# A change to a kernel

A Trainium2 kernel in raw Bass. Each change is traced through the code before it is run; then its result is given, and at the end why.

## The inputs

From the reference program:

~~~python
D_MODEL = 1024
BATCH = 1
SEQ = 128
DEPTH = 1
DEC_BATCH = 1
DEC_SEQ = 128
PAST_LEN = 128
GRID_W = 64
POOL_WIDTH = 512
POOL_GROUPS = 4
POOL_GROUP_DIM = POOL_WIDTH // POOL_GROUPS
POOL_WINDOWS = (2, 4, 8, 16)
RWKV_WIDTH = 512
RWKV_HEAD_SIZE = 64
RWKV_HEADS = RWKV_WIDTH // RWKV_HEAD_SIZE
DECAY_LORA = 64
AAA_LORA = 64
GATE_LORA = 128
N_EXPERTS = 32
TOP_K = 4
D_FF = 1024
SWIGLU_ALPHA = 1.702
SWIGLU_LIMIT = 7.0
RMS_EPS = 1e-6
GN_EPS = 1e-5 * RWKV_HEAD_SIZE
N_MOD = 6
OFF_R = POOL_WIDTH
OFF_MERGE = OFF_R + 3 * RWKV_WIDTH + 2 * DECAY_LORA + 2 * AAA_LORA + GATE_LORA
IN_COLS = OFF_MERGE + 2 * D_MODEL
SHIFT_COLS = OFF_MERGE - OFF_R
kernel_name = "pool_birwkv7_moe_prefix_dit"
~~~

The reference program's inputs, by name, type and shape:

~~~text
x_prompt: float32 [1, 128, 1024]
x_sample: float32 [1, 128, 1024]
state_fwd: float32 [1, 1, 8, 64, 64]
state_bwd: float32 [1, 1, 8, 64, 64]
c: float32 [1, 1024]
c_ctx: float32 [1024]
w_mod: float32 [1, 1024, 6144]
b_mod: float32 [1, 6144]
norm_mix_w: float32 [1, 1024]
w_in: float32 [1, 1024, 4480]
b_merge: float32 [1, 2048]
pool_w: float32 [1, 4, 128, 128]
pool_scale: float32 [1, 512]
w_pool_out: float32 [1, 512, 1024]
shift_mu: float32 [1, 1920]
decay_w0: float32 [1, 2, 512]
decay_w2: float32 [1, 2, 64, 512]
iclr_a0: float32 [1, 2, 512]
iclr_a2: float32 [1, 2, 64, 512]
gate_w2: float32 [1, 128, 512]
k_k: float32 [1, 512]
k_a: float32 [1, 512]
r_k: float32 [1, 8, 64]
ln_x_w: float32 [1, 512]
ln_x_b: float32 [1, 512]
w_rwkv_out: float32 [1, 512, 1024]
w_o: float32 [1, 1024, 1024]
norm_ffn_w: float32 [1, 1024]
router_w: float32 [1, 1024, 32]
router_b: float32 [1, 32]
expert_w_gu: float32 [1, 32, 1024, 2048]
expert_b_gu: float32 [1, 32, 2048]
expert_w_down: float32 [1, 32, 1024, 1024]
expert_b_down: float32 [1, 32, 1024]
norm_final_w: float32 [1024]
~~~

## The kernel

This version passes the check below. Parts that the changes do not touch are left out, as marked.

~~~python
import concourse.bass as bass
from concourse import mybir
from contextlib import ExitStack
F32 = mybir.dt.float32
I32 = mybir.dt.int32
U32 = mybir.dt.uint32
ALU = mybir.AluOpType
ACT = mybir.ActivationFunctionType
AX = mybir.AxisListType
P = 128
D = 1024
T = 128
NS = 2
TT = NS * T
KT = D // P
POOLW = 512
RW = 512
# ... lines 18 to 21 left out
RTILES = RCOLS // P
OFF_M = POOLW + RCOLS
WINDOWS = (2, 4, 8, 16)
NE = 32
FF = 1024
SLOTS = 64
# ... lines 28 to 86 left out
CHUNKS, AT = front_chunks()
# ... lines 88 to 96 left out
def trunk_kernel(nc, A, O, scratch):
    ctx = ExitStack()
    sems = {}
    def S(name):
        if name not in sems:
            sems[name] = ctx.enter_context(nc.semaphore(name))
        return sems[name]
    def sb(name, shape, dt=F32):
        return ctx.enter_context(nc.sbuf_tensor(name, shape, dt))
    ring = sb("ring", [P, RING, CW])
    ident = sb("ident", [P, P])
    ones = sb("ones", [P, P])
    upp = sb("upp", [P, P])
    mqr = sb("mqr", [P, 2, 2, P])
# ... lines 111 to 124 left out
    rows_a = sb("rows_a", [96, P])
# ... lines 126 to 128 left out
    cpad = sb("cpad", [P, KT, 32])
    csig = sb("csig", [P, NS, KT])
    mu = sb("mu", [P, 7, RTILES])
    kam = sb("kam", [P, NT])
    hsum = sb("hsum", [P, NT, 8])
    epsr = sb("epsr", [P, 1])
    epsg = sb("epsg", [P, 1])
# ... lines 136 to 143 stand in the diff
    pr = sb("pr", [P, RTILES, TT])
    raw = sb("raw", [P, 4, TT])
    kk = sb("kk", [P, NT, TT])
    qr = sb("qr", [P, 2, NS, NT, 2, T])
    bt = sb("bt", [P, 2, NS, NT, T])
    kt_ = sb("kt_", [P, 2, NS, NT, T])
    vt = sb("vt", [P, NS, RW])
# ... lines 151 to 153 left out
    gate = sb("gate", [P, NT, TT])
    corr = sb("corr", [P, NT, TT])
# ... lines 156 to 183 left out
    mt6 = hnT[:].rearrange("p k t -> p (k t)").rearrange("p (s d i t) -> p s d i t", s=NS, d=2, i=2 * NT)
    s0p = hnT[:, 0:4, :].rearrange("p k t -> p (k t)").rearrange("p (i h v) -> p i h v", i=2 * NT, h=2)
# ... lines 186 to 191 left out
    xn = ring[:, 8, :].rearrange("p (s c) -> p s c", s=NS)
    junk = ring[:, 9, :].rearrange("p (s c) -> p s c", s=NS)
    bfin = raw[:].rearrange("p c t -> p (c t)").rearrange("p (d q t) -> p d q t", d=2, q=NT)
    bkt = pr[:, 0:8, :].rearrange("p c t -> p (c t)").rearrange("p (j d c) -> p j d c", j=2, d=2)
# ... lines 196 to 207 stand in the diff
    bdn = area[0:2 * NE, 512:1024]
    rtw = sb("rtw", [P, KT, NE])
    rtb = sb("rtb", [NE, 1])
    wbuf = area[:, 3072:4096]
    xg = gate[:].rearrange("p c t -> p (c t)")[:, 0:512].rearrange("p (k h s) -> p k h s", k=4, h=2)
    xgt = raw[:].rearrange("p c t -> p (c t)")[:, 0:512]
    quad = sb("quad", [P, NE])
    gsb = gate[:].rearrange("p c t -> p (c t)")[:, 512:1024]
    sgb = corr[:].rearrange("p c t -> p (c t)")[:, 0:512]
    lcb = corr[:].rearrange("p c t -> p (c t)")[:, 512:1024]
# ... lines 218 to 220 left out
    pwt = kk[:].rearrange("p c t -> p (c t)")[:, 512:768].rearrange("p (i t) -> p i t", i=NS)
    p2 = vt[:, 0, 0:256].rearrange("p (i s) -> p i s", i=NS)
    pw = vt[:, 0, 256:512].rearrange("p (i s) -> p i s", i=NS)
    sele = vt[:, 1, 0:SLOTS]
    lg = sb("lg", [P, NS, NE])
    top8 = sb("top8", [P, NS, 8])
    idx8 = sb("idx8", [P, NS, 8], U32)
    idxf = sb("idxf", [P, NS, 8])
    tw = sb("tw", [P, NS, 4])
    twn = sb("twn", [P, NS, 4])
    sel = sb("sel", [P, NS, NE])
# ... lines 232 to 238 stand in the diff
    cnt = sb("cnt", [NE, 8])
    fl = sb("fl", [NE, 3])
    posc = sb("posc", [NE, 3])
# ... lines 242 to 246 left out
    banks = [ctx.enter_context(nc.psum_tensor(f"bank{i}", [P, 512], F32)) for i in range(8)]
    def ring_in(c):
        n = CHUNKS[c][2]
        rt = min(KT, CW // n)
        return ring[:, slot_of(c), 0:rt * n].rearrange("p (k n) -> p k n", k=rt)
    def arrived(eng, c):
        eng.wait_ge(S(f"slot{slot_of(c)}_full"), 16 * USE[c])
    rwv = {n: A[n] for n in ("w_in", "w_mod", "w_pool_out", "w_rwkv_out", "w_o")}
    def unit_bank(u):
        return banks[2 + u % 2][:, 0:TT]
    MODA_BANK = (5, 7)
    CUM_BANK = (4, 5, 6, 7, 4, 5, 4, 5)
    U_BANK = ((4, 5), (6, 7), (4, 5), (6, 7))
# ... lines 260 to 266 stand in the diff
    def _(sp):
        sp.dma_start(x[:, 0, :], A["x_prompt"][0]).then_inc(S("x_in"), 16)
        sp.dma_start(x[:, 1, :], A["x_sample"][0]).then_inc(S("x_in"), 16)
# ... lines 270 to 273 left out
        rows(rows_a, 0, r128(A["c_ctx"]), 8, "rows_a_in")
        rows(rows_a, 8, r128(A["c"][0]), 8, "rows_a_in")
        rows(rows_a, 16, r128(A["b_mod"][0]), 48, "rows_a_in")
        rows(rows_a, 64, r128(A["norm_mix_w"][0]), 8, "rows_a_in")
        rows(rows_a, 72, r128(A["norm_ffn_w"][0]), 8, "rows_a_in")
        rows(rows_a, 80, r128(A["b_merge"][0]), 16, "rows_a_in")
        def chunk(c):
# ... lines 281 to 283 left out
            sp.dma_start(ring_in(c), src).then_inc(S(f"slot{slot_of(c)}_full"), 16)
# ... lines 285 to 302 left out
        for d in range(2):
            sp.dma_start(w2[d][d * HS:(d + 1) * HS, :], A["decay_w2"][0, d]).then_inc(S("lora_in"), 16)
            sp.dma_start(a2[d][d * HS:(d + 1) * HS, :], A["iclr_a2"][0, d]).then_inc(S("lora_in"), 16)
        next_chunk(AT["R", 7])
        sp.dma_start(w0row, A["decay_w0"].to_broadcast([P, 2, RW])).then_inc(S("lora_in"), 16)
        sp.dma_start(gw2, A["gate_w2"][0]).then_inc(S("lora_in"), 16)
        for c in range(AT["R", 7] + 1, AT["R", 3] + 1):
            next_chunk(c)
        for d, n in enumerate(("state_fwd", "state_bwd")):
            for q in range(NT):
                sp.dma_start(s0raw[:, d, q, :].rearrange("v (h k) -> v h k", h=2),
                             A[n][0, 0, 2 * q:2 * q + 2].rearrange("h v k -> v h k")).then_inc(S("state_in"), 16)
        for c in range(AT["R", 3] + 1, AT["M", 0]):
            next_chunk(c)
        sp.dma_start(poolw[:], A["pool_w"][0].rearrange("g c d -> c g d")).then_inc(S("poolw_in"), 16)
        for c in range(AT["M", 0], AT["PO", 0]):
            next_chunk(c)
        sp.dma_start(rtw[:], A["router_w"][0].rearrange("(k p) e -> p k e", p=P)).then_inc(S("router_in"), 16)
        sp.dma_start(rtb[:], A["router_b"].rearrange("o e -> e o")).then_inc(S("router_in"), 16)
# ... lines 322 to 342 left out
        sp.wait_ge(S("rout_used"), KT)
# ... lines 344 to 360 left out
    def _(pool):
        g = nc.gpsimd
        n = [0]
        def step(ins):
            n[0] += 1
            ins.then_inc(S("pool_step"), 1)
            pool.wait_ge(S("pool_step"), n[0])
        def signal(ins, name, count):
            ins.then_inc(S(name), 1)
            pool.wait_ge(S(name), count)
# ... lines 371 to 427 left out
        pool.wait_ge(S("front_mm"), AFTER["rk"])
# ... lines 429 to 434 left out
        signal(g.memset(ring[:, 4:6, :], 0.0), "yz_ready", 2)
        pool.wait_ge(S("grow_ready"), 1)
        pool.dma_start(scratch.rearrange("g s (k p) -> (g s k) p", p=P), grow).then_inc(S("gates_out"), 16)
        pool.wait_ge(S("gates_out"), 16)
        pool.wait_ge(S("x6_mm"), 2)
        step(g.memset(s0p, 0.0))
        for h in range(2):
# ... lines 442 to 460 stand in the diff
        tr = nc.tensor.transpose
        pe.wait_ge(S("consts_ready"), IDENT)
        pe.wait_ge(S("rows_a_in"), 96)
        tr(banks[0][:, 0:96], rows_a[:], ident[0:96, 0:96]).then_inc(S("front_mm"), 1)
        for s in range(NS):
            pe.wait_ge(S("xn_ready"), s + 1)
            for k in range(KT):
                b = banks[1 + k // 2]
                last = tr(b[:, (k % 2) * TT + s * T:(k % 2) * TT + (s + 1) * T], xn[:, s, k * P:(k + 1) * P], ident[:])
        last.then_inc(S("front_mm"), 1)
        def mod_rows(kind, b, out, done):
# ... lines 472 to 495 left out
        tr(banks[0][:, 128:183], rows_b[:], ident[0:55, 0:55]).then_inc(S("front_mm"), 1)
# ... lines 497 to 517 left out
        for _ in range(2):
            mm(banks[5][:, :], ones[:], mqr[:].rearrange("p d k t -> p (d k t)"), start=True, stop=True)
        mm(banks[5][:, :], ones[:], pband[:].rearrange("p g t -> p (g t)"), start=True, stop=True).then_inc(S("front_mm"), 1)
# ... lines 521 to 536 left out
        def decay_mm():
# ... lines 538 to 540 left out
            for d in range(2):
                for s in range(NS):
                    mm(banks[4 + 2 * d + s][:, :], pr[:, 12, s * T:(s + 1) * T], w2[d], start=True, stop=True).then_inc(S("z_done"), 1)
# ... lines 544 to 765 left out
        def kq(s, d):
# ... lines 767 to 776 left out
            for p in range(2):
# ... lines 778 to 782 left out
                else:
                    pe.wait_ge(S("bk_ready"), 4)
                    pe.wait_ge(S("grow_ready"), 1)
# ... lines 786 to 820 left out
        def y(s):
            pe.wait_ge(S("u_ev"), 2 * s + 2)
            pe.wait_ge(S("kq_ev"), 12 * s + 12)
            for q in range(NT):
                for d in range(2):
# ... lines 826 to 831 left out
                    if s == 1:
                        for h in range(2):
                            r = slice(h * HS, (h + 1) * HS)
                            last = mm(banks[0][r, q * T:(q + 1) * T], s0t[r, d * NT + q, :], qr[r, d, s, q, 1, :], start=False, stop=(d == 1))
            last.then_inc(S("y_mm"), 1)
        def state():
            pe.wait_ge(S("kq_ev"), 20)
            pe.wait_ge(S("bk_ready"), 4)
            for d in range(2):
                for q in range(NT):
                    o = banks[2 + d][:, q * P:(q + 1) * P]
                    mm(o, us[:, d, q, :, :].rearrange("p h v -> p (h v)"), bkt[:, 0, d, q * P:(q + 1) * P], start=True, stop=False)
                    last = mm(o, vt[:, 0, q * P:(q + 1) * P], bkt[:, 1, d, q * P:(q + 1) * P], start=False, stop=True)
            last.then_inc(S("state_mm"), 1)
# ... lines 846 to 852 stand in the diff
        for n in range(8):
            x5(n)
            if n + 2 < 8:
# ... lines 856 to 883 left out
        last.then_inc(S("late_mm"), 1)
        def branch(kind, src, done, tiles):
            for m in tiles:
# ... lines 887 to 890 left out
                elif m >= 4:
                    pe.wait_ge(S("rout_used" if kind == "RO" else "pout_used"), m - 3)
# ... lines 893 to 898 left out
        for q in range(NT):
            last = mm(banks[5][0:8, 0:TT], hsum[:, q, :], raw[:, q, :], start=(q == 0), stop=(q == NT - 1))
        last.then_inc(S("late_mm"), 1)
        branch("PO", pmT, "pout_mm", range(2, 4))
        pe.wait_ge(S("spread_ready"), 1)
        pe.wait_ge(S("istd_ready"), 1)
        for q in range(NT):
# ... lines 906 to 967 stand in the diff
        for s in range(NS):
            last = mm(banks[7][0:NE, 64:65], sel[:, s, :], ones[:, 0:1], start=(s == 0), stop=(s == 1))
        last.then_inc(S("late_mm"), 1)
        def gather():
            for s in range(NS):
                for h in range(2):
                    last = mm(banks[6][h * SLOTS:(h + 1) * SLOTS, :], p2[:, s, 0:SLOTS], x2t[:, s, h * 512:(h + 1) * 512],
                              start=(s == 0), stop=(s == NS - 1))
            last.then_inc(S("gathered"), 1)
        def gather_turn():
            for jj in range(2):
                for i in range(2):
# ... lines 980 to 991 stand in the diff
        mm(banks[7][:, 96:96 + EXTRA], eidx[0:NE, :], e16[:, 0, :], start=True, stop=True)
        mm(banks[7][:, 128:128 + EXTRA], ones[0:NE, :], e16[:, 1, :], start=True, stop=True).then_inc(S("late_mm"), 1)
        zero_sums(3)
# ... lines 995 to 997 left out
        def up_bias(b, r):
            for h in range(2):
                q = slice((r + h) * NE, (r + h + 1) * NE)
                mm(b[h * SLOTS:(h + 1) * SLOTS, :], sele[q, :], bgu[q, :], start=True, stop=False)
        pe.wait_ge(S("bgu_in"), 64)
        pe.wait_ge(S("bdn_in"), 32)
# ... lines 1004 to 1067 left out
    def _(act):
        af = nc.scalar.activation
        act.wait_ge(S("x_in"), 32)
        act.wait_ge(S("consts_ready"), IDENT)
        for s in range(NS):
            af(junk[:, s, :], x[:, s, :], ACT.Square, accum_out=stat[:, s:s + 1]).then_inc(S("sq_done"), 1)
        act.wait_ge(S("sq_done"), 2)
        af(stat[:, 2:4], stat[:, 0:2], ACT.Sqrt, bias=epsr[:], scale=1.0 / D).then_inc(S("rms1_ready"), 1)
        act.wait_ge(S("prm_ready"), 1)
        af(csig[:].rearrange("p s k -> p (s k)"), prm[:, 0:16], ACT.Sigmoid).then_inc(S("csig_ready"), 1)
        for g in range(2):
            act.wait_ge(S("moda_mm"), MC * (g + 1))
            af(mrow_a[:, g, :], banks[MODA_BANK[g]][:, 0:TT], ACT.Copy).then_inc(S("mrow_ready"), 1)
        act.wait_ge(S("front_mm"), AFTER["xnT"])
        act.wait_ge(S("moda_ready"), 1)
        for k in range(4):
            for s in range(NS):
                o = (k % 2) * TT + s * T
                last = af(hnT[:, k, s * T:(s + 1) * T], banks[1 + k // 2][:, o:o + T], ACT.Identity,
                          bias=moda[:, 0, k, s:s + 1], scale=moda[:, 1, k, s:s + 1])
            last.then_inc(S("hna_ready"), 1)
        def raw_out(n):
# ... lines 1090 to 1092 left out
            af(raw[:, n % 4, :], banks[n % 2][:, 0:TT], ACT.Copy).then_inc(S("raw_copied"), 1)
        def b_out(r):
            act.wait_ge(S("modb_mm"), MC * (r + 1))
            af(mrow_b[:, r, :], unit_bank(2 * r), ACT.Copy).then_inc(S("fill_used"), 1)
        def b_turn_out(r):
            act.wait_ge(S("modbt_mm"), r + 1)
            af(modt[:, r, :, :].rearrange("p (j h) s -> p h j s", h=2),
               unit_bank(2 * r + 1).rearrange("p (h j s) -> p h j s", h=2, j=MG)[:, :, :, 0:NS], ACT.Copy).then_inc(S("fill_used"), 1)
        def merge_out(m):
# ... lines 1102 to 1104 left out
            af(merge[:, m, :], unit_bank(m), ACT.Sigmoid, bias=prm[:, 80 + m:81 + m]).then_inc(S("fill_used"), 1)
# ... lines 1106 to 1108 left out
        def iclr_out(j):
            d = j // 2
            act.wait_ge(S("a_done"), j + 1)
            for q in range(2 * (j % 2), 2 * (j % 2) + 2):
                last = af(aa[:, d, q, :], banks[4 + j][:, (q % 2) * TT:(q % 2 + 1) * TT], ACT.Sigmoid,
                          bias=prb[:, 19 + 4 * d + q:20 + 4 * d + q])
            last.then_inc(S("a_ready"), 1)
        def gate_out(j):
            act.wait_ge(S("front_mm"), AFTER["gate0"] + j)
            af(gate[:, 2 * j:2 * j + 2, :].rearrange("p c t -> p (c t)"), banks[4 + j][:, :], ACT.Copy).then_inc(S("gate_ready"), 1)
        def cum_out(i):
# ... lines 1120 to 1127 left out
            af(bt[:, d, s, 2 * t2:2 * t2 + 2, :], ps[:, :, 1, :], ACT.Exp, scale=DECAY).then_inc(S("cum_used"), 1)
# ... lines 1129 to 1131 left out
        af(pr[:, 12, :], pr[:, 12, :], ACT.Tanh).then_inc(S("th_ready"), 1)
        raw_out(2)
        act.wait_ge(S("mix_done"), POS[14] + 1)
        af(pr[:, 14, :], pr[:, 14, :], ACT.Sigmoid).then_inc(S("th_ready"), 1)
# ... lines 1136 to 1144 left out
        act.wait_ge(S("front_mm"), AFTER["s0"])
        af(s0t[:].rearrange("p i v -> p (i v)"), banks[6][:, :], ACT.Copy).then_inc(S("s0_ready"), 1)
# ... lines 1147 to 1159 left out
        act.wait_ge(S("front_mm"), AFTER["norm"])
# ... lines 1161 to 1172 left out
        for s in range(NS):
            af(utok[:, s, :], banks[s][:, :], ACT.Copy).then_inc(S("utok_ready"), 1)
        for s in range(NS):
            act.wait_ge(S("front_mm"), AFTER["vt0"] + s)
            af(vt[:, s, :], banks[6 + s][:, :], ACT.Copy).then_inc(S("vt_ready"), 1)
# ... lines 1178 to 1181 left out
        act.wait_ge(S("front_mm"), AFTER["pooled"])
        for j in range(2):
            af(pooled[:, 2 * j:2 * j + 2, :].rearrange("p g t -> p (g t)"), banks[6 + j][:, :], ACT.Copy).then_inc(S("pooled_ready"), 1)
        merge_out(2)
        merge_out(3)
        def states_out(j):
            act.wait_ge(S("rkk_ready"), 1)
            for d in range(2):
                act.wait_ge(S("bk_done"), 2 * j + d + 1)
                af(bkt[:, j, d, :], banks[6 + d][:, :], ACT.Copy).then_inc(S("bk_ready"), 1)
        states_out(0)
        act.wait_ge(S("front_mm"), AFTER["mixed"])
# ... lines 1194 to 1202 left out
        def m5_out(n):
            act.wait_ge(S("m5_mm"), n + 1)
            af(mt5[:, n, :, :].rearrange("p q t -> p (q t)"), banks[n % 2][:, 0:TT], ACT.Copy).then_inc(S("m5_ev"), 1)
# ... lines 1206 to 1218 left out
        def m6_out(s, d):
            act.wait_ge(S("m6_mm"), 2 * s + d + 1)
            af(mt6[HI, s, d, :, :].rearrange("p i t -> p (i t)"), banks[d][HI, :], ACT.Copy).then_inc(S("m6_ev"), 1)
        def x6_out(s, d):
# ... lines 1223 to 1228 left out
            af(dst, ps.rearrange("p (i t) -> p i t", i=2 * NT), ACT.Copy, scale=-1.0).then_inc(S("x6_ev"), 1)
        def z_out(s, d):
# ... lines 1231 to 1235 left out
            af(zs[:, d, :, :].rearrange("p i v -> p (i v)"), banks[d][:, :], ACT.Copy, scale=-1.0).then_inc(S("z_ev"), 1)
        def u_out(s, d):
# ... lines 1238 to 1243 left out
            af(us[:, d, :, :, :].rearrange("p q h v -> p (q h v)"), banks[d][:, :], ACT.Copy).then_inc(S("u_ev"), 1)
# ... lines 1245 to 1260 left out
        for h in range(2):
            r = slice(h * HS, (h + 1) * HS)
            for dd in range(2):
                last = af(so[r, dd * NT:(dd + 1) * NT, :], banks[2 + dd][r, :].rearrange("p (q k) -> p q k", q=NT)[:, :, r], ACT.Copy)
# ... lines 1265 to 1269 left out
            for h in range(2):
                act.dma_start(O[2 + dd][0, 0].rearrange("(q h) v k -> h v q k", h=2)[h],
                              so[h * HS:(h + 1) * HS, dd * NT:(dd + 1) * NT, :]).then_inc(S("stored"), 16)
# ... lines 1273 to 1296 stand in the diff
        last.then_inc(S("exp_ready"), 1)
        def gathered_out(n):
            act.wait_ge(S("gathered"), n)
            af(xgt, banks[6][:, :], ACT.Copy).then_inc(S("xgt_ready"), 1)
        def gather_turn_out(n):
            act.wait_ge(S("xgT_done"), n)
            af(xg.rearrange("p k h s -> p (k h s)"), banks[6][:, :], ACT.Copy).then_inc(S("xg_ready"), 1)
        gathered_out(1)
        gather_turn_out(1)
        def expert(it):
            act.wait_ge(S("g_ready"), it + 1)
            af(sgb, gsb, ACT.Sigmoid, scale=ALPHA).then_inc(S("sg_ready"), 1)
            act.wait_ge(S("pwt_done"), it + 1)
            af(pwt.rearrange("p s t -> p (s t)"), banks[7][:, 0:TT], ACT.Copy).then_inc(S("pwt_ready"), 1)
            gathered_out(it + 2)
            act.wait_ge(S("chunk_used"), it * NU + NU)
            af(ysb, banks[4][:, :], ACT.Copy).then_inc(S("ysb_ready"), 1)
# ... lines 1314 to 1320 left out
        for s in range(NS):
            act.wait_ge(S("res_ready"), s + 1)
            af(hnT[:, 4 * s:4 * s + 4, :].rearrange("p k t -> p (k t)"), x[:, s, :], ACT.Square, accum_out=fstat[:, s:s + 1]).then_inc(S("sq_done"), 1)
            act.wait_ge(S("sq_done"), 11 + s)
            af(fstat[:, 2 + s:3 + s], fstat[:, s:s + 1], ACT.Sqrt, bias=epsr[:], scale=1.0 / D).then_inc(S("rms3_ready"), 1)
# ... lines 1326 to 1329 left out
    def _(dve):
        v = nc.vector
        MUL, ADD, SUB = ALU.mult, ALU.add, ALU.subtract
        n = [0]
        def step(ins):
            n[0] += 1
            ins.then_inc(S("dve_step"), 1)
        def sync():
            dve.wait_ge(S("dve_step"), n[0])
        def own(ins):
            step(ins)
            sync()
        def last_of(name, count):
            dve.wait_ge(S(name), count)
        def bc(ap, m):
            return ap.unsqueeze(1).to_broadcast([P, m, ap.shape[-1]])
        def col(ap, m):
            return ap.unsqueeze(2).to_broadcast([P, ap.shape[-1], m])
        dve.wait_ge(S("front_mm"), AFTER["prmT"])
# ... lines 1349 to 1351 left out
        for s in range(NS):
            v.tensor_scalar(xn[:, s, :], x[:, s, :], stat[:, s:s + 1], None, MUL).then_inc(S("xn_ready"), 1)
# ... lines 1354 to 1359 left out
        dve.wait_ge(S("front_mm"), AFTER["prbT"])
# ... lines 1361 to 1367 left out
        v.tensor_scalar(kam[:], prb[:, 31:35], -1.0, 1.0, MUL, ADD).then_inc(S("prb_ready"), 1)
# ... lines 1369 to 1374 left out
        v.scalar_tensor_tensor(moda[:, 1, :, :], moda[:, 1, :, :], 1.0, col(prm[:, 64:72], NS), ADD, MUL).then_inc(S("moda_ready"), 1)
        last_of("moda_ready", 1)
        dve.wait_ge(S("front_mm"), AFTER["xnT"])
# ... lines 1378 to 1385 left out
        v.tensor_scalar(tri[:, 1, :, :], mqr[:, 1, :, :], rowlo[:], -1.0, ADD, ADD).then_inc(S("tri_ready"), 1)
        dve.wait_ge(S("front_mm"), AFTER["pcnt"])
# ... lines 1388 to 1391 left out
        v.tensor_tensor(pband[:], pband[:], bc(ident[:], 4), SUB).then_inc(S("pband_ready"), 1)
# ... lines 1393 to 1424 left out
        for i in range(4):
            dve.wait_ge(S("z_done"), i + 1)
            v.tensor_tensor(sig[:, i // 2, i % 2, :], banks[4 + i][:, :], w0row[:, i // 2, :], ADD).then_inc(S("zb_ready"), 1)
# ... lines 1428 to 1433 left out
        v.tensor_tensor(corr[:], kk[:], kk[:], MUL).then_inc(S("ksq_ready"), 1)
# ... lines 1435 to 1447 left out
        dve.wait_ge(S("front_mm"), AFTER["inorm"])
# ... lines 1449 to 1466 left out
        v.tensor_copy(tick[:], ones[:, 0:1]).then_inc(S("fin_ready"), 1)
# ... lines 1468 to 1470 left out
        for i in range(4):
            dve.wait_ge(S("umat_mm"), i + 1)
            dve.wait_ge(S("cum_done"), 8)
            for h in range(2):
                v.tensor_tensor(Um[:, 8 * i + 4 * h:8 * i + 4 * h + 4, :], banks[U_BANK[i][h]][:].rearrange("p (i t) -> p i t", i=4),
                                bc(upp[:], 4), MUL).then_inc(S("umat_ev"), 1)
# ... lines 1477 to 1488 left out
        dve.wait_ge(S("front_mm"), AFTER["rk"])
# ... lines 1490 to 1516 left out
                step(last)
        last.then_inc(S("leaf_ready"), 1)
        dve.wait_ge(S("fill_used"), 8)
# ... lines 1520 to 1528 stand in the diff
        def y5_out(n):
            dve.wait_ge(S("x5_mm"), n + 1)
            for a in range(2):
# ... lines 1532 to 1536 left out
        def kq_out(s, d):
# ... lines 1538 to 1542 left out
            for p in range(2):
                dve.wait_ge(S("kq_mm"), 3 * n + p + 2)
                for h in range(2):
                    v.tensor_tensor(kqm(s, d)[:, h, 2 * p:2 * p + 2, :, :].rearrange("p q k t -> p q (k t)"),
                                    banks[4 + 2 * p + h][:].rearrange("p (q c) -> p q c", q=2),
                                    bc(mqr[:, d, :, :].rearrange("p k t -> p (k t)"), 2), MUL).then_inc(S("kq_ev"), 1)
        def y_out(s):
            dve.wait_ge(S("y_mm"), s + 1)
            v.tensor_tensor(kk[:, :, s * T:(s + 1) * T], banks[0][:].rearrange("p (q t) -> p q t", q=NT),
                            corr[:, :, s * T:(s + 1) * T], ADD).then_inc(S("y_evac"), 1)
# ... lines 1553 to 1559 stand in the diff
        kq_out(0, 0)
        kq_out(0, 1)
        dve.wait_ge(S("m6_mm"), 4)
        kq_out(1, 0)
# ... lines 1564 to 1566 left out
        last_of("y_evac", 2)
        dve.wait_ge(S("late_mm"), AFTER["mean"])
# ... lines 1569 to 1573 left out
        v.tensor_tensor(raw[:], kk[:], kk[:], MUL).then_inc(S("ysq_ready"), 1)
        dve.wait_ge(S("gstd_ready"), 1)
        v.reciprocal(hst, hst).then_inc(S("istd_ready"), 1)
        def merge_pool(m):
            dve.wait_ge(S("pout_mm"), m + 1)
            v.tensor_tensor(ms[:, m, :], merge[:, m, :], banks[m % 4][:, 0:TT], MUL).then_inc(S("pout_used"), 1)
        for m in range(4):
            merge_pool(m)
        dve.wait_ge(S("late_mm"), AFTER["istd"])
        for j in range(2):
            step(v.tensor_tensor(pair(kk, j), pair(kk, j), banks[(4, 6)[j]][:, :], MUL))
        sync()
        for q in range(NT):
            step(v.tensor_scalar(kk[:, q, :], kk[:, q, :], prb[:, 39 + q:40 + q], prb[:, 43 + q:44 + q], MUL, ADD))
        sync()
# ... lines 1589 to 1636 stand in the diff
        v.tensor_scalar(fstat[:, 0:2], top8[:, :, 0], -1.0, None, MUL).then_inc(S("top_ready"), 1)
        for s in range(NS):
            step(v.max_index(idx8[:, s, :], top8[:, s, :], lg[:, s, :]))
        sync()
        own(v.tensor_copy(idxf[:], idx8[:]))
        dve.wait_ge(S("consts_ready"), LISTS)
        def over_choices(ap):
            return ap.unsqueeze(3).to_broadcast([P, NS, 4, NE])
        iot = iota2[:, 0:NE].unsqueeze(1).unsqueeze(1).to_broadcast([P, NS, 4, NE])
# ... lines 1646 to 1655 stand in the diff
        v.reduce_sum(cnt[:, 1:2], fl[:], axis=AX.X).then_inc(S("extra_ready"), 1)
        dve.wait_ge(S("late_mm"), AFTER["pos"])
        own(v.tensor_copy(cnt[:, 2:3], banks[7][0:NE, 65:66]))
        own(v.tensor_scalar(posc[:], iota3[0:NE, :], cnt[:, 2:3], None, ADD))
        for c in range(3):
            own(v.tensor_scalar(oh16[:, c, :], iota2[0:NE, 0:EXTRA], posc[:, c:c + 1], fl[:, c:c + 1], ALU.is_equal, MUL))
        step(v.tensor_tensor(e16[:, 0, :], oh16[:, 0, :], oh16[:, 1, :], ADD))
        own(v.scalar_tensor_tensor(e16[:, 1, :], oh16[:, 1, :], 2.0, oh16[:, 0, :], MUL, ADD))
        step(v.tensor_tensor(e16[:, 0, :], e16[:, 0, :], oh16[:, 2, :], ADD))
        own(v.scalar_tensor_tensor(e16[:, 1, :], oh16[:, 2, :], 3.0, e16[:, 1, :], MUL, ADD))
        v.tensor_scalar(e16[:, 1, :], e16[:, 1, :], float(SLOTS), None, MUL).then_inc(S("e16_ready"), 1)
# ... lines 1667 to 1672 left out
        dve.wait_ge(S("late_mm"), AFTER["list"])
# ... lines 1674 to 1676 left out
        v.tensor_copy(tick[:], ones[:, 0:1]).then_inc(S("items_ready"), 1)
        dve.wait_ge(S("items_ready"), 1)
        n_items = dve.value_load(item[0:1, ITEMS:ITEMS + 1], min_val=NE, max_val=NE + EXTRA)
        with dve.Fori(0, n_items) as it:
# ... lines 1681 to 1698 left out
            v.scalar_tensor_tensor(act_, lcb, 1.0, sgb, ADD, MUL).then_inc(S("act_ready"), 1)
# ... lines 1700 to 1703 left out
        dve.wait_ge(S("gbc_in"), 64)
        dve.wait_ge(S("wfin_in"), 16)
        for s in range(NS):
            dve.wait_ge(S(("scattered_ctx", "scattered_lat")[s]), n_items)
            for h in range(2):
                cs = slice(512 * h, 512 * h + 512)
                step(v.tensor_tensor(gbc[:, s, cs], gbc[:, s, cs], banks[2 * s + h][:, :], MUL))
            sync()
            v.tensor_tensor(x[:, s, :], x[:, s, :], gbc[:, s, :], ADD).then_inc(S("res_ready"), 1)
        for s in range(NS):
# ... lines 1714 to 1716 left out
            v.scalar_tensor_tensor(x[:, s, :], x[:, s, :], fstat[:, 2 + s:3 + s], wbuf, MUL, MUL).then_inc(S("out_ready"), 1)
    return ctx
_INS = ['x_prompt', 'x_sample', 'state_fwd', 'state_bwd', 'c', 'c_ctx', 'w_mod', 'b_mod', 'norm_mix_w', 'w_in', 'b_merge',
        'pool_w', 'pool_scale', 'w_pool_out', 'shift_mu', 'decay_w0', 'decay_w2', 'iclr_a0', 'iclr_a2', 'gate_w2',
        'k_k', 'k_a', 'r_k', 'ln_x_w', 'ln_x_b', 'w_rwkv_out', 'w_o', 'norm_ffn_w', 'router_w', 'router_b',
        'expert_w_gu', 'expert_b_gu', 'expert_w_down', 'expert_b_down', 'norm_final_w']
_OUTS = [(1, 128, 1024), (1, 128, 1024), (1, 1, 8, 64, 64), (1, 1, 8, 64, 64)]
def kernel(**inputs):
# ... lines 1725 to 1727 left out
    nc = bacc.Bacc("TRN2", target_bir_lowering=False, num_devices=1)
    arrays, A = {}, {}
    for name in _INS:
        a = np.ascontiguousarray(inputs[name])
# ... lines 1732 to 1738 stand in the diff
    return tuple(r.results[0][f"out_{i}"] for i in range(4))
~~~

## The check

Each version is built for the chip and then run in the instruction-level simulator with its race detector on. The run must end, and the outputs must be finite and agree with the reference within bounds. A version can fail by a data race, a semaphore race, a deadlock, NaN or inf, wrong values, a read of memory that it has not written, or a refusal by the build. The simulator fills memory that was never written with NaN and refuses most reads of bytes that still belong to an earlier tile.

## Change 1, to the kernel above

~~~diff
--- before.py
+++ after.py
@@ -136,8 +136,8 @@
     moda = sb("moda", [P, 2, KT, NS])
     modb = sb("modb", [P, 4, KT, NS])
     modt = sb("modt", [P, 4, KT, NS])
-    gcol = sb("gcol", [P, 2, NS, KT])
-    grow = rows_a[0:2 * NS * KT, :]
+    gcol = sb("gcol", [P, 4, NS, KT])
+    grow = rows_a[0:4 * NS * KT, :]
     x = sb("x", [P, NS, D])
     stat = sb("stat", [P, 8])
     hnT = sb("hnT", [P, KT, TT])
@@ -196,12 +196,13 @@
     area = qr[:].rearrange("p d s c k t -> p (d s c k t)")
     merge = ring[:, 2:4, :].rearrange("p g (m t) -> p (g m) t", m=KT)
     x2t = bt[:].rearrange("p d s c t -> p (d s c t)").rearrange("p (s c) -> p s c", s=NS)
-    HA = 5
     zero = raw[:, 3, 0:P]
     XT = (2, 3, 6, 7)
-    dgr = raw[:, 0, :].rearrange("p (s t) -> p s t", s=NS)
-    rbc = raw[:, 1, :]
     sqp = raw[:, 2, 0:2 * NT].rearrange("p (s c) -> p s c", s=NS)
+    scale2 = area[:, 1024:3072].rearrange("p (s c) -> p s c", s=NS)
+    shift2 = [area[:, 3072:4096], pr[:, 8:12, :].rearrange("p m t -> p (m t)")]
+    rws = pr[:, 12:14, :].rearrange("p m t -> p (m t)").rearrange("p (s k e) -> p s k e", s=NS, k=KT)
+    sqj = [(gate, kk)[i // 4][:, i % 4, :] for i in range(8)]
     ms = kt_[:].rearrange("p d s c t -> p (d s c t)").rearrange("p (m t) -> p m t", m=KT)
     gbc = pr[:, 0:8, :].rearrange("p m t -> p (m t)").rearrange("p (s c) -> p s c", s=NS)
     bgu = area[:, 0:512]
@@ -232,7 +233,7 @@
     comb = sb("comb", [P, NS, NE])
     tick = sb("tick", [P, 1])
     rank = sb("rank", [P, NS, NE])
-    lgT = vt[0:NE, 1, SLOTS:SLOTS + TT]
+    cst = vt[:, 1, SLOTS:SLOTS + NS * NE].rearrange("p (s e) -> p s e", s=NS)
     gf = gate[:].rearrange("p c t -> p (c t)")
     oh4 = gf[:, 512:768].rearrange("p (s j e) -> p s j e", s=NS, j=4)
     cw4 = gf[:, 768:1024].rearrange("p (s j e) -> p s j e", s=NS, j=4)
@@ -260,7 +261,7 @@
     UNITS = [u for r in range(4) for u in (("R", r), ("X", r))] + [("M", m) for m in range(16)]
     AFTER = {n: i + 1 for names in (
         ("prmT", "xnT", "prbT", "pcnt", "gate0", "gate1", "s0", "norm", "inorm", "vt0", "vt1", "rk", "pooled", "mixed"),
-        ("grow", "mean", "var", "istd", "x1T", "rbc", "logits", "lg", "rank", "pos", "list")) for i, n in enumerate(names)}
+        ("grow", "mean", "var", "istd", "shift", "shiftb", "logits", "rank", "pos", "list")) for i, n in enumerate(names)}
     IDENT, ZEROS, MASKS, LISTS = 1, 2, 3, 4
     block = ctx.enter_context(nc.Block())
     @block.sync
@@ -442,19 +443,23 @@
             r = slice(h * HS, (h + 1) * HS)
             signal(g.tensor_copy(s0p[r, :, h, :], s0t[r, :, :]), "s0p_ready", h + 1)
         pool.wait_ge(S("y_mm"), 2)
-        for gi in range(2):
-            if gi:
-                pool.wait_ge(S("wo_used"), 8)
-            for s in range(NS):
-                pool.dma_start(gbc[:, s, :], scratch[gi, s:s + 1, :].to_broadcast([P, D])).then_inc(S("gbc_in"), 16)
-            if gi == 0:
-                pool.wait_ge(S("yn_ready"), 1)
-                signal(g.memset(zero, 0.0), "zero_ready", 1)
-                for r in range(4):
-                    pool.dma_start(bgu[r * NE:(r + 1) * NE, :], A["expert_b_gu"][0][:, r * 512:(r + 1) * 512]).then_inc(S("bgu_in"), 16)
-                for r in range(2):
-                    pool.dma_start(bdn[r * NE:(r + 1) * NE, :], A["expert_b_down"][0][:, r * 512:(r + 1) * 512]).then_inc(S("bdn_in"), 16)
-                pool.dma_start(wbuf, A["norm_final_w"].rearrange("(a n) -> a n", a=1).to_broadcast([P, D])).then_inc(S("wfin_in"), 16)
+        for s in range(NS):
+            pool.dma_start(gbc[:, s, :], scratch[0, s:s + 1, :].to_broadcast([P, D])).then_inc(S("gbc_in"), 16)
+        for s in range(NS):
+            pool.dma_start(scale2[:, s, :], scratch[2, s:s + 1, :].to_broadcast([P, D])).then_inc(S("mod_in"), 16)
+        for s in range(NS):
+            pool.dma_start(shift2[s], scratch[3, s:s + 1, :].to_broadcast([P, D])).then_inc(S("mod_in"), 16)
+        pool.wait_ge(S("yn_ready"), 1)
+        signal(g.memset(zero, 0.0), "zero_ready", 1)
+        for r in range(4):
+            pool.dma_start(bgu[r * NE:(r + 1) * NE, :], A["expert_b_gu"][0][:, r * 512:(r + 1) * 512]).then_inc(S("bgu_in"), 16)
+        for r in range(2):
+            pool.dma_start(bdn[r * NE:(r + 1) * NE, :], A["expert_b_down"][0][:, r * 512:(r + 1) * 512]).then_inc(S("bdn_in"), 16)
+        pool.wait_ge(S("wo_used"), 8)
+        for s in range(NS):
+            pool.dma_start(gbc[:, s, :], scratch[1, s:s + 1, :].to_broadcast([P, D])).then_inc(S("gbc_in"), 16)
+        pool.wait_ge(S("x2_ready"), 2)
+        pool.dma_start(wbuf, A["norm_final_w"].rearrange("(a n) -> a n", a=1).to_broadcast([P, D])).then_inc(S("wfin_in"), 16)
     @block.tensor
     def _(pe):
         mm = nc.tensor.matmul
@@ -846,7 +851,7 @@
         def grow_turn():
             pe.wait_ge(S("gcol_ready"), 1)
             pe.wait_ge(S("bk_ready"), 4)
-            tr(banks[6][0:32, 0:P], gcol[:].rearrange("p g s k -> p (g s k)"), ident[:]).then_inc(S("late_mm"), 1)
+            tr(banks[6][0:64, 0:P], gcol[:].rearrange("p g s k -> p (g s k)"), ident[:]).then_inc(S("late_mm"), 1)
         m5(0)
         m5(1)
         grow_turn()
@@ -906,62 +911,53 @@
             last = mm(banks[(4, 6)[q // 2]][:, (q % 2) * TT:(q % 2 + 1) * TT], spread[:, q, :], hst, start=True, stop=True)
         last.then_inc(S("late_mm"), 1)
         branch("PO", pmT, "pout_mm", range(4, KT))
+        pe.wait_ge(S("router_in"), 32)
+        for k in range(KT):
+            last = mm(banks[7][0:NE, 0:NS], rtw[:, k, :], modb[:, 1, k, :], start=(k == 0), stop=(k == KT - 1))
+        last.then_inc(S("late_mm"), 1)
         pe.wait_ge(S("yn_ready"), 1)
         branch("RO", kk, "rout_mm", range(KT))
+        pe.wait_ge(S("shift_ready"), 1)
+        mm(banks[7][:, NE:NE + NS * NE], ones[0:NE, :], lg[0:NE, :, :].rearrange("p s e -> p (s e)"), start=True, stop=True).then_inc(S("late_mm"), 1)
         def x1_turn(c):
             for s in range(NS):
                 pe.wait_ge(S("wo_used"), 2 * c + s + 1)
                 for k in (2 * c, 2 * c + 1):
                     last = tr(banks[XT[c]][:, (k % 2) * TT + s * T:(k % 2) * TT + (s + 1) * T], x[:, s, k * P:(k + 1) * P], ident[:])
+            last.then_inc(S("x1t_mm"), 1)
+        def logits(c):
+            pe.wait_ge(S("x1a_ready"), c + 1)
+            pe.wait_ge(S("x1d_ready"), c + 1)
+            for k in (2 * c, 2 * c + 1):
+                for s in range(NS):
+                    last = mm(banks[4 + s][:, 0:NE], hnT[:, k, s * T:(s + 1) * T], rws[:, s, k, :], start=(k == 0), stop=(k == KT - 1))
             return last
+        def zero_sums(j):
+            mm(banks[j][:, :], zero, mqr[:].rearrange("p d k t -> p (d k t)"), start=True, stop=True)
         pe.wait_ge(S("rout_used"), KT)
         for c in range(4):
             arrived(pe, AT["WO", c])
             for s in range(NS):
                 n = 2 * c + s
-                if n >= 4:
-                    pe.wait_ge(S("wo_used"), n - 3)
+                if n >= 2:
+                    pe.wait_ge(S("wo_used"), n - 1)
                 for k in range(KT):
-                    last = mm(banks[(0, 1, 5, 4)[n % 4]][:, 0:256], ms[:, k, s * T:(s + 1) * T], ring_in(AT["WO", c])[:, k, :],
+                    last = mm(banks[n % 2][:, 0:256], ms[:, k, s * T:(s + 1) * T], ring_in(AT["WO", c])[:, k, :],
                               start=(k == 0), stop=(k == KT - 1))
                 last.then_inc(S("wo_mm"), 1)
+            if c == 1:
+                pe.wait_ge(S("rws_ready"), 1)
             if c:
                 x1_turn(c - 1)
-        x1_turn(3).then_inc(S("late_mm"), 1)
-        for _ in range(2):
-            mm(banks[5][:, :], ones[:], mqr[:].rearrange("p d k t -> p (d k t)"), start=True, stop=True)
-        pe.wait_ge(S("dgr_ready"), 1)
-        mm(banks[0][:, 0:TT], ones[:], dgr.rearrange("p s t -> p (s t)"), start=True, stop=True).then_inc(S("late_mm"), 1)
-        for _ in range(2):
-            mm(banks[5][:, :], ones[:], mqr[:].rearrange("p d k t -> p (d k t)"), start=True, stop=True)
-        pe.wait_ge(S("router_in"), 32)
-        def logits(k):
-            if k < HA:
-                pe.wait_ge(S("hn2a_ready"), k + 1)
-            else:
-                pe.wait_ge(S("hn2d_ready"), k - HA + 1)
-            last = mm(banks[5][0:NE, 0:TT], rtw[:, k, :], hnT[:, k, :], start=(k == 0), stop=(k == KT - 1))
-            if k == KT - 1:
-                last.then_inc(S("late_mm"), 1)
-        def x2_turn(k):
-            for s in range(NS):
-                last = tr(banks[2 * s + k // 4][:, (k % 4) * P:(k % 4 + 1) * P], hnT[:, k, s * T:(s + 1) * T], ident[:])
-            if k == KT - 1:
-                last.then_inc(S("x2_mm"), 1)
-        def lg_turn(_):
-            pe.wait_ge(S("lgT_ready"), 1)
-            for s in range(NS):
-                last = tr(banks[6][:, 256 + s * NE:256 + (s + 1) * NE], lgT[:, s * T:(s + 1) * T], ident[0:NE, 0:NE])
-            last.then_inc(S("late_mm"), 1)
-        for unit, k in ((logits, 0), (x2_turn, 0), (logits, 1), (x2_turn, 1), (logits, 2), (x2_turn, 2), (logits, 3), (logits, 4),
-                        (logits, 5), (logits, 6), (logits, 7), (x2_turn, 3), (x2_turn, 4), (lg_turn, 0), (x2_turn, 5),
-                        (x2_turn, 6), (x2_turn, 7)):
-            unit(k)
-        def zero_sums(j):
-            pe.wait_ge(S("x2_ready"), j + 1)
-            mm(banks[j][:, :], zero, mqr[:].rearrange("p d k t -> p (d k t)"), start=True, stop=True)
+            if c >= 2:
+                logits(c - 2)
+        x1_turn(3)
+        logits(2)
         pe.wait_ge(S("zero_ready"), 1)
         zero_sums(0)
+        logits(3).then_inc(S("late_mm"), 1)
+        zero_sums(1)
+        zero_sums(2)
         pe.wait_ge(S("sel_done"), 1)
         mm(banks[6][:, 0:2 * NE], upp[:], sel[:].rearrange("p s e -> p (s e)"), start=True, stop=True)
         mm(banks[6][:, NE:2 * NE], ones[:], sel[:, 0, :], start=False, stop=True, skip_group_check=True)
@@ -980,12 +976,10 @@
                     c = 2 * jj + i
                     last = tr(banks[6][:, c * P:(c + 1) * P], xgt[:, 2 * P * jj + i:2 * P * (jj + 1):2], ident[:])
             last.then_inc(S("xgT_done"), 1)
-        for j in (1, 2):
-            zero_sums(j)
         pe.wait_ge(S("extra_ready"), 1)
         mm(banks[7][0:NE, 65:66], upp[0:NE, 0:NE], cnt[:, 1:2], start=True, stop=True)
         mm(banks[7][:, 66:67], ones[0:NE, :], cnt[:, 1:2], start=True, stop=True).then_inc(S("late_mm"), 1)
-        pe.wait_ge(S("x2_ready"), 4)
+        pe.wait_ge(S("x2_ready"), 2)
         pe.wait_ge(S("sel_ready"), 1)
         gather()
         pe.wait_ge(S("e16_ready"), 1)
@@ -1273,24 +1267,18 @@
         act.wait_ge(S("late_mm"), AFTER["var"])
         act.wait_ge(S("y_evac"), 2)
         af(hst, banks[5][0:8, 0:TT], ACT.Sqrt, bias=epsg[0:8, :], scale=1.0 / HS).then_inc(S("gstd_ready"), 1)
+        def x1_out(c):
+            act.wait_ge(S("x1t_mm"), c + 1)
+            af(hnT[:, 2 * c, :], banks[XT[c]][:, 0:TT], ACT.Copy).then_inc(S("x1a_ready"), 1)
         for n in range(8):
             c, s = n // 2, n % 2
             act.wait_ge(S("wo_used"), n + 1)
-            af(x2t[:, s, 256 * c:256 * (c + 1)], x[:, s, 256 * c:256 * (c + 1)], ACT.Square, accum_out=sqp[:, s, c:c + 1]).then_inc(S("sq_done"), 1)
+            af(sqj[n], x[:, s, 256 * c:256 * (c + 1)], ACT.Square, accum_out=sqp[:, s, c:c + 1]).then_inc(S("sq_done"), 1)
+            if c and s:
+                x1_out(c - 1)
+        x1_out(3)
         act.wait_ge(S("sqsum_ready"), 1)
         af(stat[:, 6:8], stat[:, 4:6], ACT.Sqrt, bias=epsr[:], scale=1.0 / D).then_inc(S("rms2_ready"), 1)
-        for k in range(HA):
-            if k % 2 == 0:
-                act.wait_ge(S("xs_ready"), k // 2 + 1)
-            for s in range(NS):
-                h = hnT[:, k, s * T:(s + 1) * T]
-                last = af(h, h, ACT.Identity, bias=modb[:, 1, k, s:s + 1], scale=modb[:, 2, k, s:s + 1])
-            last.then_inc(S("hn2a_ready"), 1)
-        act.wait_ge(S("late_mm"), AFTER["logits"])
-        af(lgT, banks[5][0:NE, 0:TT], ACT.Identity, bias=rtb[:, 0:1]).then_inc(S("lgT_ready"), 1)
-        act.wait_ge(S("x2_mm"), 1)
-        for j in range(4):
-            af(x2t[:, j // 2, (j % 2) * 512:(j % 2 + 1) * 512], banks[j][:, :], ACT.Copy).then_inc(S("x2_ready"), 1)
         act.wait_ge(S("top_ready"), 1)
         for s in range(NS):
             last = af(tw[:, s, :], top8[:, s, 0:4], ACT.Exp, bias=fstat[:, s:s + 1])
@@ -1520,9 +1508,10 @@
         own(v.tensor_tensor(modb[:].rearrange("p g k s -> p (g k) s"), modt[:].rearrange("p g k s -> p (g k) s"),
                             col(prm[:, 32:64], NS), ADD))
         step(v.scalar_tensor_tensor(modb[:, 2, :, :], modb[:, 2, :, :], 1.0, col(prm[:, 72:80], NS), ADD, MUL))
-        for gi, m in enumerate((0, 3)):
+        sync()
+        for gi, m in enumerate((0, 3, 2, 1)):
             last = v.tensor_copy(gcol[:, gi, :, :], modb[:, m, :, :].rearrange("p k s -> p s k"))
-            if gi == 0:
+            if gi < 3:
                 step(last)
         last.then_inc(S("gcol_ready"), 1)
         last_of("leaf_ready", 2)
@@ -1553,7 +1542,7 @@
         y5_out(0)
         y5_out(1)
         dve.wait_ge(S("late_mm"), AFTER["grow"])
-        v.tensor_copy(grow, banks[6][0:32, 0:P]).then_inc(S("grow_ready"), 1)
+        v.tensor_copy(grow, banks[6][0:64, 0:P]).then_inc(S("grow_ready"), 1)
         for i in range(2, 8):
             y5_out(i)
         dve.wait_ge(S("merge_mm"), 16)
@@ -1589,48 +1578,65 @@
         v.tensor_tensor(kk[:], kk[:], gate[:], MUL).then_inc(S("yn_ready"), 1)
         for m in range(4, KT):
             merge_pool(m)
+        dve.wait_ge(S("late_mm"), AFTER["shift"])
+        own(v.tensor_scalar(cnt[:, 4:4 + NS], banks[7][0:NE, 0:NS], rtb[:, 0:1], None, ADD))
+        for s in range(NS):
+            last = v.tensor_scalar(lg[0:NE, s, :], ident[0:NE, 0:NE], cnt[:, 4 + s:5 + s], None, MUL)
+            if s == 0:
+                step(last)
+        last.then_inc(S("shift_ready"), 1)
+        for s in range(NS):
+            last = v.tensor_tensor(rws[:, s, :, :], rtw[:], modb[:, 2, :, s].unsqueeze(2).to_broadcast([P, KT, NE]), MUL)
+            if s == 0:
+                step(last)
+        last.then_inc(S("rws_ready"), 1)
         last_of("yn_ready", 1)
         last_of("pout_used", KT)
         for m in range(KT):
             dve.wait_ge(S("rout_mm"), m + 1)
             own(v.tensor_tensor(gate[:, m % 4, :], merge[:, KT + m, :], banks[m % 4][:, 0:TT], MUL))
             v.tensor_tensor(ms[:, m, :], ms[:, m, :], gate[:, m % 4, :], ADD).then_inc(S("rout_used"), 1)
+        dve.wait_ge(S("late_mm"), AFTER["shiftb"])
+        step(v.tensor_copy(cst, banks[7][:, NE:NE + NS * NE].rearrange("p (s e) -> p s e", s=NS)))
+        def x1_out(c):
+            dve.wait_ge(S("x1t_mm"), c + 1)
+            v.tensor_copy(hnT[:, 2 * c + 1, :], banks[XT[c]][:, TT:2 * TT]).then_inc(S("x1d_ready"), 1)
         dve.wait_ge(S("gbc_in"), 32)
         for c in range(4):
             for s in range(NS):
                 i = 2 * c + s
                 dve.wait_ge(S("wo_mm"), i + 1)
                 cs = slice(256 * c, 256 * c + 256)
-                own(v.tensor_tensor(corr[:, i % 4, :], banks[(0, 1, 5, 4)[i % 4]][:, 0:256], gbc[:, s, cs], MUL))
+                own(v.tensor_tensor(corr[:, i % 4, :], banks[i % 2][:, 0:256], gbc[:, s, cs], MUL))
                 v.tensor_tensor(x[:, s, cs], x[:, s, cs], corr[:, i % 4, :], ADD).then_inc(S("wo_used"), 1)
+            if c == 0:
+                dve.wait_ge(S("mod_in"), 64)
+            if c:
+                x1_out(c - 1)
+            if c < 3:
+                last_of("wo_used", 2 * c + 2)
+                for s in range(NS):
+                    step(v.tensor_tensor(x2t[:, s, cs], x[:, s, cs], scale2[:, s, cs], MUL))
+        x1_out(3)
+        last_of("wo_used", 8)
+        for s in range(NS):
+            step(v.tensor_tensor(x2t[:, s, cs], x[:, s, cs], scale2[:, s, cs], MUL))
         dve.wait_ge(S("sq_done"), 10)
         v.reduce_sum(stat[:, 4:6], sqp, axis=AX.X).then_inc(S("sqsum_ready"), 1)
         dve.wait_ge(S("rms2_ready"), 1)
         own(v.reciprocal(stat[:, 4:6], stat[:, 6:8]))
-        for s in range(NS):
-            last = v.tensor_scalar(dgr[:, s, :], ident[:], stat[:, 4 + s:5 + s], None, MUL)
-            if s == 0:
-                step(last)
-        last.then_inc(S("dgr_ready"), 1)
-        dve.wait_ge(S("late_mm"), AFTER["rbc"])
-        own(v.tensor_copy(rbc, banks[0][:, 0:TT]))
-        for j in range(4):
-            v.tensor_tensor(hnT[:, 2 * j:2 * j + 2, :], banks[XT[j]][:, :].rearrange("p (k t) -> p k t", k=2), bc(rbc, 2), MUL).then_inc(S("xs_ready"), 1)
-        last_of("xs_ready", 4)
-        last_of("gcol_ready", 1)
-        for k in range(HA, KT):
-            for s in range(NS):
-                h = hnT[:, k, s * T:(s + 1) * T]
-                last = v.tensor_scalar(h, h, modb[:, 2, k, s:s + 1], modb[:, 1, k, s:s + 1], MUL, ADD)
-            last.then_inc(S("hn2d_ready"), 1)
+        def x2_out(s):
+            v.scalar_tensor_tensor(x2t[:, s, :], x2t[:, s, :], stat[:, 4 + s:5 + s], shift2[s], MUL, ADD).then_inc(S("x2_ready"), 1)
         def choose(n, e):
             for s in range(NS):
                 last = v.tensor_scalar(p2[:, s, :], iota2[:], base[:, bass.ds(n, 1)], rank[:, s, bass.ds(e, 1)], ADD, ALU.is_equal)
             last.then_inc(S("sel_ready"), 1)
         def expert_row(e):
             v.tensor_copy(sele, quad[:, bass.ds(e, 1)].to_broadcast([P, SLOTS])).then_inc(S("sele_ready"), 1)
-        dve.wait_ge(S("late_mm"), AFTER["lg"])
-        own(v.tensor_copy(lg[:].rearrange("p s e -> p (s e)"), banks[6][:, 256:256 + NS * NE]))
+        dve.wait_ge(S("late_mm"), AFTER["logits"])
+        for s in range(NS):
+            step(v.scalar_tensor_tensor(lg[:, s, :], banks[4 + s][:, 0:NE], stat[:, 4 + s:5 + s], cst[:, s, :], MUL, ADD))
+        sync()
         for s in range(NS):
             step(v.max(top8[:, s, :], lg[:, s, :]))
         sync()
@@ -1646,10 +1652,12 @@
         own(v.tensor_tensor(oh4, iot, over_choices(idxf[:, :, 0:4]), ALU.is_equal))
         v.reduce_sum(sel[:], oh4.rearrange("p s j e -> p s e j"), axis=AX.X).then_inc(S("sel_done"), 1)
         last_of("sel_done", 1)
+        x2_out(0)
         dve.wait_ge(S("late_mm"), AFTER["rank"])
         own(v.scalar_tensor_tensor(rank[:], banks[6][:, 0:2 * NE].rearrange("p (s e) -> p s e", s=NS), 1.0, sel[:], ADD, MUL))
         own(v.tensor_scalar(rank[:], rank[:], -1.0, None, ADD))
         choose(0, 0)
+        x2_out(1)
         expert_row(0)
         own(v.tensor_copy(cnt[:, 0:1], banks[7][0:NE, 64:65]))
         own(v.tensor_scalar(fl[:], thr3[0:NE, :], cnt[:, 0:1], None, ALU.is_lt))
@@ -1732,7 +1740,7 @@
         arrays[f"in_{name}"] = a
         A[name] = nc.dram_tensor(f"in_{name}", a.shape, mybir.dt.from_np(a.dtype), kind="ExternalInput").ap()
     outs = [nc.dram_tensor(f"out_{i}", s, F32, kind="ExternalOutput").ap() for i, s in enumerate(_OUTS)]
-    scratch = nc.dram_tensor("gate_rows", (2, NS, D), F32, kind="Internal").ap()
+    scratch = nc.dram_tensor("gate_rows", (4, NS, D), F32, kind="Internal").ap()
     ctx = trunk_kernel(nc, A, outs, scratch)
     ctx.close()
     r = run_bass_kernel_spmd(nc, [arrays], core_ids=[0])
~~~

### Trace

1. Hunks in order.
- `gcol` grows to 4 groups and `grow` to `rows_a[0:64]`.
- New views: `scale2` (area 1024:3072), `shift2` (area 3072:4096 and pr 8:12), `rws` (pr 12:14), `sqj` (gate, kk), `cst` (vt[:,1,64:128]). `dgr`, `rbc`, `HA` and `lgT` go.
- `AFTER` replaces x1T, rbc and lg by shift and shiftb.
- Pool: loads `mod_in`, and moves the second `gbc` load and `wbuf`.
- PE: grow turn to 64 rows, shift and shiftb in bank 7, x1 turns in banks 2, 3, 6, 7, logits in banks 4 and 5, WO in banks 0 and 1, zero sums moved.
- ACT: squares into `sqj`, x1 copies; hn2, lgT and x2 copies removed.
- DVE: gcol copies, `cst`, `rws`, `x2t` products, `x2_out`.
- `scratch` gets 4 groups.

2. Gates. `modb[:, 2]` is rewritten by a `step`, and the new `sync()` closes it before the copies. `enumerate((0, 3, 2, 1))` gives gate 1, gate 2, scale, shift. Steps are counted for gi 0 to 2, and the last copy carries `gcol_ready`. The transpose [128, 64] to `banks[6][0:64, 0:P]` needs ident [128, 128], which it has. `rows_a` has 96 rows, so 64 fit, and its only printed reader is the first front turn. `(g s k) p` is 4·2·8 = 64 rows into a scratch of that size. Group 2 is scale and group 3 shift, as Pool reads them.

3. Does `mod_in` write over live bytes? Pool waits `y_mm` 2. `y(1)` is the last printed reader of `qr`, and a matmul increment fires in program order on PE, so area 1024:4096 is free. `bgu` is 0:512 and `bdn` 512:1024, so `scale2` begins after them. In pr, tiles 8 to 11 are v and 12, 13 the lora inputs; `z_done` and the vt copies are far earlier. Further views of pr in lines 151 to 191 are left out, so nothing is claimed about them.

4. `wbuf` shares bytes with `shift2[0]`. Pool now waits `x2_ready` 2 before that load; `x2_out(0)` and `x2_out(1)` give exactly 2. The second `gbc` load waits `wo_used` 8, after all reads of the first. `gbc_in` goes 32 then 64, and no increment of the second pair can meet the wait for 32.

5. `late_mm` order on PE: grow, mean, var, istd, shift, shiftb, logits(3), the count matmul (rank), pos, list. That is the tuple, value for value: shift 5, shiftb 6, logits 7, rank 8.

6. Shift. PE waits `router_in` 32; the router DMAs come before the PO chunks on sp, so they are issued. `modb` is covered by `gcol_ready`. Bank 7 was last used by kq, and `kq_ev` was waited in y. DVE adds `rtb` into `cnt[:, 4:6]`, inside [32, 8], with `own`. It then writes diagonals into `lg[0:32]`. PE multiplies ones[0:32, :] by [32, 64] into columns 32:96, so every row holds the shift term. The RO branch lies between, and DVE needs no later PE result before `rws_ready`, so no cycle. `rtw` is read by DVE after late_mm 5, which follows PE's router wait. `rws` takes 2·8·32 = 512 floats, exactly two tiles.

7. WO loop. n=0,1: banks 0, 1, after `rout_used` 8. n=2 waits `wo_used` 1, n=7 waits 6: correct for two banks. c=1: PE issues n=2,3, then `x1_turn(0)` after `wo_used` 1, 2. ACT reaches `x1_out(0)` after n=3, DVE after its fourth product; both wait `x1t_mm` 1. c=2: `logits(0)` needs `x1a_ready` 1 and `x1d_ready` 1, neither of which needs later PE work. c=3: `logits(1)`. Tail: `x1_turn(3)`, `logits(2)`, `logits(3)`. No deadlock.

8. Does `x1_turn(3)` overwrite `cst`'s source in bank 7? The copy is a `step` before the first WO `own`, whose sync covers it; PE waits `wo_used` 8. Closed. Bank 6 was read for istd before `yn_ready`. Banks 4 and 5 hold one logits group each, so no `first_mm` clears another's bits.

9. Do ACT and DVE conflict on the turned bank? ACT runs `af(hnT[:, 2 * c, :], banks[XT[c]][:, 0:TT], ...)`, DVE copies `banks[XT[c]][:, TT:2 * TT]`. Both are released by the same `x1t_mm`, and for c=3 they can start together. The Trainium skill says on its PSUM page that ScalarE and VectorE reads in one bank and quadrant at once raise a collision on silicon, even at disjoint columns. No printed line orders the two. They are both reads, of different bytes, so no value depends on the order. Whether the check's race detector counts two such reads is not shown; this stays open as a risk. The `hnT` destinations are separate tiles.

10. Removed waits. `zero_sums` dropped `x2_ready`, which had guarded the x2 turns in banks 0 to 3. Now banks 0 and 1 are free at `wo_used` 8, bank 2 by `logits(0)`'s waits, bank 3 by `logits(1)`'s. `zero_ready` precedes the first sum, and the memset on raw tile 3 follows `yn_ready`.

11. Squares. `sqj[0..3]` are gate tiles, last read by DVE before the eighth `rout_used`; `sqj[4..7]` are kk tiles, read by PE for RO before that. ACT waits `wo_used`. DVE writes `oh4` in gate only after `sq_done` 10 = 2 + 8. `sqp` is raw tile 2, apart from `zero`.

12. `x2t`. For c=0 DVE waits `mod_in` 64 (four loads), then `wo_used` 2, and multiplies columns 0:256. After the loop `cs` is still 768:1024 and `wo_used` 8 is waited. `x2_out` forms x·scale·istd + shift; the steps are closed by the `own` of the reciprocal. `gather` waits `x2_ready` 2, which both calls deliver without needing the gather. Logits are istd·(x·rws) + `cst`: the same algebra as before, in fp32.

13. Space: `gcol` grows 256 bytes per partition from 128, which is small. Operands are legal: Pool touches no PSUM, and DVE takes one PSUM input per instruction.

14. Everything with an ordering need closes on a printed wait. The riskiest new access is the pair of reads in step 9. For values, `x1a_ready` and `x1d_ready` before each `logits(c)` close it; only a detector that counts simultaneous reads in one bank would refuse it. The forecast is a pass, with a bank conflict as the main alternative.

Verdict before the run: it passes the check (chance of passing: 66 in 100).

### Result

The version failed with a data race.

~~~text
PsumBankConflict: PSUM bank conflict (core 0): Activation READ(bank2) and the earlier DVE READ(bank2) both use PSUM bank 2, partitions 0-31, and nothing orders them: the earlier instruction is DVE instruction #376 and engine Activation is only synchronized with DVE instructions through #375.
Prior Instruction I-3446 : DVE TensorCopy wait:S[x1t_mm]>=1 out=[dt.float32@hnT_set+256:[[2048, 128], [1, 256]]] in=[dt.float32@bank2_set+256:[[512, 128], [1, 256]]]  update:S[x1d_ready]++1
Current Instruction I-2694 : ACT Activation wait:S[x1t_mm]>=1 out=[dt.float32@hnT_set:[[2048, 128], [1, 256]]] in=[dt.float32@bank2_set:[[512, 128], [1, 256]], 0, 1, 0] func=ActivationFunctionType.Copy  update:S[x1a_ready]++1
~~~

## Trying a fix

Step 9 found this pair: the current ACT read of bank2 columns 0:256 and DVE instruction #376, reading 256:512, both start at `x1t_mm` 1, while ACT is synchronized only through #375. ACT's `x1_out(c)` has to wait for `x1d_ready` c + 1, for all four turns.

~~~diff
--- before.py
+++ after.py
@@ -1270,4 +1270,5 @@
         def x1_out(c):
             act.wait_ge(S("x1t_mm"), c + 1)
+            act.wait_ge(S("x1d_ready"), c + 1)
             af(hnT[:, 2 * c, :], banks[XT[c]][:, 0:TT], ACT.Copy).then_inc(S("x1a_ready"), 1)
         for n in range(8):
~~~

Each DVE copy now ends before ACT reads the same bank, in banks 2, 3, 6 and 7. The count c + 1 matches one DVE increment per turn, in order. DVE's `x1_out(c)` needs `x1t_mm` but no ACT copy of that turn, and PE reaches `logits(c)` only afterwards, so no cycle forms. The remaining risk is a later fault that the first stop hid, perhaps on left-out lines; a pass is likelier. Chance of passing: 85 in 100.

The patched version passed the check.

The run confirms that the new wait orders ACT's copy behind DVE's in each bank and brings no deadlock; the patched version was not run on a chip. It cures the fault with no more order than one shared bank needs. It gives up the overlap of the two copies of a turn and keeps the rest of the change. A wait for `x1a_ready` in DVE's `x1_out` would order the same pair.

## Why change 1 failed

The deciding rule is on the Trainium skill's PSUM page: two engines must not use one bank and quadrant at once, reads against reads and disjoint columns included. Before the change DVE alone read the x1 turns out of each `XT` bank, in one `tensor_tensor` over the whole bank, so those turns had no second reader.

A chip would be harmed where the reads overlap: that page reports `PSUM_COLLISION` and mostly wrong data for colliding readers (not run here).

The trace in hindsight. Step 9 found the very pair and kept it as a risk, but judged it harmless to the values: "They are both reads, of different bytes, so no value depends on the order." That contradicts the page the step itself cites, which measured ScalarE reads against VectorE reads at disjoint columns and found wrong data. The step also left open whether the detector counts two reads; the run shows that it does.

The run stopped at c=0, where the pair is already unordered, since the DVE copy follows the increment that gives `wo_used` 4, the last DVE increment ACT waits for before its copy.

Step 14 repeats the error: "Everything with an ordering need closes on a printed wait." Its claim that, for values, `x1a_ready` and `x1d_ready` before each `logits(c)` close the pair is false for a chip too: they ordered PE behind the copies, not the copies against each other. The patched version makes `x1d_ready` do both.

Steps 4, 5 and 10 hold: the counts of `gbc_in` and `x2_ready`, the order of `late_mm` and the bank reuse by the zero sums.

To carry over. When a change lets two engines use one PSUM bank, such as ScalarE and VectorE that share its evacuation, look for a wait between the two engines, or for separate banks or quadrants. Two engines at once in one bank and quadrant conflict, even when both only read and their columns are disjoint.
